# A change to a kernel

A Trainium2 kernel in raw Bass. Each change is traced through the code before it is run; then its result is given, and at the end why.

## The inputs

From the reference program:

~~~python
D_MODEL = 1024
BATCH = 1
SEQ = 256
DEPTH = 2
N_MEM = 256
HEAD_DIM = 64
MIX_WIDTH = D_MODEL
MEM_HEADS = 4
MEM_WIDTH = MEM_HEADS * HEAD_DIM
MAIN_WIDTH = MIX_WIDTH - MEM_WIDTH
SB_HEADS = MAIN_WIDTH // HEAD_DIM
CONV_WIDTH = 3
D_FF = -(-8 * D_MODEL // (3 * 256)) * 256
N_A_LAYERS = DEPTH // 2
N_B_LAYERS = DEPTH - N_A_LAYERS
BLOCK_Q = 128
EPS = 1e-6
DEPTH_2 = 1
GRID_W = 64
CTX_LEN = 256
N_MOD = 6
SGU_WIDTH = 1024
SGU_CHUNK = 128
SGU_GROUPS = 8
SGU_GROUP_DIM = SGU_WIDTH // SGU_GROUPS
GLA_HEADS = 4
GLA_KEY_DIM = D_MODEL // 2
GLA_VAL_DIM = D_MODEL
GLA_HEAD_K = GLA_KEY_DIM // GLA_HEADS
GLA_HEAD_V = GLA_VAL_DIM // GLA_HEADS
GLA_RANK = 16
GLA_GATE_NORMALIZER = 16.0
GLA_CHUNK = 64
D_FF_2 = 2816
CONV_K = 3
IN_SPLITS = (SGU_WIDTH, SGU_WIDTH, GLA_KEY_DIM, GLA_VAL_DIM, D_MODEL, D_MODEL, GLA_KEY_DIM, GLA_VAL_DIM, 2 * GLA_RANK)
D_IN = sum(IN_SPLITS)
OFF_KVG = sum(IN_SPLITS[:6])
_drawn_inputs = setup_inputs
def setup_inputs(seed=0):
    out = dict(first_inputs(seed))
    for name, value in second_inputs(seed + 1).items():
        if name != "x":
            out[name + "_2"] = value
    return out
def setup_inputs(seed=0):
    import zlib
    import numpy as np
    out = dict(_drawn_inputs(seed))
    spreads = {}
    factors = {'kv_norm': 17.176,
     'ffn_norm': 3.302,
     'mem_norm': 8.0,
     'final_norm': 2.761,
     'ctx_2': 3.027,
     'c_ctx_2': 4.365,
     'b_ada_2': 5.273,
     'sgu_ln_g_2': 26.73,
     'sgu_ln_b_2': 200.0,
     'sgu_b_2': 13.506,
     'gla_w2_2': 3.039,
     'gla_b2_2': 8.0,
     'gla_norm_g_2': 15.176,
     'ffn_conv_b_2': 64.0,
     'norm2_g_2': 5.302}
    for name, (base, spread) in spreads.items():
        noise = np.random.default_rng([zlib.crc32(name.encode()), seed]).standard_normal(out[name].shape)
        drawn = base * np.exp(spread * noise) if base else spread * noise
        out[name] = __import__('jax').numpy.asarray(drawn.astype(out[name].dtype))
    for name, factor in factors.items():
        out[name] = (out[name] * factor).astype(out[name].dtype)
    return out
~~~

## The kernel

This version passes the check below. Parts that the changes do not touch are left out, as marked.

~~~python
from contextlib import ExitStack, contextmanager
import numpy as np
import concourse.bass as bass
from concourse import mybir
P = 128
D = 1024
KC = D // P
T = 256
TT = T // P
FF = 2816
FC = FF // P
HD = 64
MAIN = 768
MC = MAIN // P
SBH = MAIN // HD
MEMH = 4
NMOD = 48
GH = 4
GCH = 64
GN = T // GCH
ROWS, COLS = 4, 64
RANK = 16
EPS = 1e-6
RING = 4
RAW = 6
# ... lines 26 to 28 left out
ACT = mybir.ActivationFunctionType
ALU = mybir.AluOpType
AX = mybir.AxisListType.X
EN = mybir.EngineType
ENGINES = [EN.PE, EN.Activation, EN.DVE, EN.Pool, EN.SP]
FFN_SLOTS = 3 * FC
N_SLOTS = (2 * (2 + 2) + 20 + KC + FFN_SLOTS + 12 + KC + KC + FFN_SLOTS + NMOD + 13
           + 8 + 8 + 1 + 4 + 4 + 8 + 8 + 8 + 8 + 3 * KC + FFN_SLOTS)
VEC_PARTS = [("mem_norm", 8), ("mix0", 8), ("mix1", 8), ("kv", 8), ("ffn0", 8), ("ffn1", 8), ("final", 8),
             ("norm1", 8), ("norm2", 8), ("final2", 8), ("conv", 3 * MC), ("b_ada", NMOD),
             ("gla_b2", 2 * GH), ("gla_g", 8), ("fconv", 9 * FC), ("fconv_b", FC), ("c", 16)]
VEC_AT, VEC_N = {}, 0
# ... lines 41 to 43 left out
class Mark:
    def __init__(self, counter, n, loop):
        self.counter, self.n, self.loop = counter, n, loop
    def value(self):
        if self.loop is None:
            return self.n
        per = self.loop.per.get(self.counter, 0)
        if self.loop.open:
            return self.n + self.loop.i * per
        return self.n + (self.loop.count - 1) * per
class Counter:
    def __init__(self, sem):
        self.sem, self.n, self.loop = sem, 0, None
    def after(self, instruction):
        instruction.then_inc(self.sem, 1)
        self.n += 1
        return Mark(self, self.n, self.loop)
    def last(self):
        return Mark(self, self.n, self.loop)
class Loop:
    def __init__(self, i, count, per):
        self.i, self.count, self.per, self.open = i, count, per, True
def wait(engine, *marks):
    for m in marks:
        if m is not None:
            engine.wait_ge(m.counter.sem, m.value())
def build(nc, stream, vec, xT, memT, ctxT, sq_consts, masks, scan_mask, sgu_bc, sgu_wT, gla_w2, out):
    pe, act, dve, pool, sp = nc.tensor, nc.scalar, nc.vector, nc.gpsimd, nc.sync
    with ExitStack() as ctx:
        def sb(name, shape, dt=F32):
            return ctx.enter_context(nc.sbuf_tensor(name, shape, dt))
        def sem(name):
            return ctx.enter_context(nc.semaphore(name))
# ... lines 77 to 79 left out
        X = sb("X", [P, KC, T])
        H = (sb("H_hi", [P, KC, T], F32R), sb("H_lo", [P, KC, T], F32R))
        Y = (sb("Y_hi", [P, KC, T], F32R), sb("Y_lo", [P, KC, T], F32R))
        SQ = sb("SQ", [P, KC, T])
        RS = sb("RS", [P, 2, T])
        G = (sb("G_hi", [P, T], F32R), sb("G_lo", [P, T], F32R))
        GF = sb("GF", [P, 2, T])
# ... lines 87 to 89 left out
        V = sb("V", [P, VEC_N])
        MOD = sb("MOD", [P, NMOD, 2])
        GS = sb("GS", [P, 3, KC])
        CW = sb("CW", [P, KC, P], F32R)
        ROWS4 = sb("ROWS4", [4, 512])
        EPS_COL = sb("EPS_COL", [P, 1])[:]
        CSF = sb("CSF", [P, KC, 2])
        small = sb("small", [P, 64])
        W2 = sb("W2", [P, 512])
        LR = sb("LR", [P, T])
        ARENA = sb("ARENA", [P, 24832])
        def area(at, *shape):
            n = int(np.prod(shape))
            assert at + n <= 24832
            v = ARENA[:, at:at + n]
            if len(shape) == 1:
                return v
            names = "abc"[:len(shape)]
            return v.rearrange(f"p ({' '.join(names)}) -> p {' '.join(names)}",
                               **{names[i]: shape[i] for i in range(1, len(shape))})
        PS = ctx.enter_context(nc.psum_tensor("PS", [P, 8, 512], F32))
# ... lines 111 to 114 left out
        hi, lo, used = Counter(sem("split_hi")), Counter(sem("split_lo")), Counter(sem("slot_used"))
        cP, cA, cD, cG = (Counter(sem(f"{e}_steps")) for e in ("pe", "act", "dve", "pool"))
        fetched = Counter(None)
        counters = [fetched, hi, lo, used, cP, cA, cD, cG]
        @contextmanager
        def loop(count, slots, act_steps, dve_steps, pool_steps=0):
            per = {fetched: slots, hi: slots, lo: slots, used: slots, cA: act_steps, cD: dve_steps,
                   cG: pool_steps}
            assert slots % RING == 0 and slots % RAW == 0
            start = [c.n for c in counters]
            with nc.Fori(0, count, engines=ENGINES) as i:
                this = Loop(i, count, per)
                for c in counters:
                    c.loop = this
                yield i
            this.open = False
            for c, n in zip(counters, start):
                c.loop = None
                assert c.n - n == per.get(c, 0), (c.sem, c.n - n, per.get(c, 0))
                c.n = n + count * per.get(c, 0)
        def load():
            n = fetched.n
            fetched.n += 1
            if n >= N_SLOTS:
                return
            this = lo.loop
            step = 0 if this is None else this.i * this.per[lo]
            if n >= RAW:
                sp.wait_ge(lo.sem, step + (n - RAW + 1))
            sp.dma_start(raw[n % RAW][:], stream[n] if this is None else
                         stream[bass.ds(step + n, 1)].rearrange("a p n -> (a p) n")).then_inc(loaded[n % RAW], 16)
        def refill():
            load()
            n = hi.n
            if n >= N_SLOTS:
                return
            r, q, this = n % RING, n % RAW, hi.loop
            step = 0 if this is None else this.i * this.per[hi]
            act.wait_ge(loaded[q], (0 if this is None else this.i * (16 * this.per[hi] // RAW))
                        + 16 * (n // RAW + 1))
            if n >= RING:
                act.wait_ge(used.sem, step + (n - RING + 1))
            m = hi.after(act.activation(w_hi[r][:], raw[q][:], ACT.Copy))
            wait(dve, m)
            lo.after(dve.tensor_tensor(w_lo[r][:], raw[q][:], w_hi[r][:], ALU.subtract))
        def slot():
            n = used.n
            pe.wait_ge(lo.sem, n + 1 + (0 if used.loop is None else used.loop.i * used.loop.per[used]))
            return n % RING
        free = {b: [] for b in range(8)}
        def claim(*banks):
            for b in banks:
                wait(pe, *free[b])
                free[b] = []
        def emptied(banks, *marks):
            for b in banks:
                free[b] = list(marks)
        def mm3(o, wh, wl, xh, xl, start, stop):
            pe.matmul(o, wh, xh, start=start, stop=False, skip_group_check=True)
            pe.matmul(o, wh, xl, start=False, stop=False, skip_group_check=True)
            return pe.matmul(o, wl, xh, start=False, stop=stop, skip_group_check=True)
        def mm(o, w, x, start=True, stop=True):
            return pe.matmul(o, w, x, start=start, stop=stop, skip_group_check=True)
        def tall_slot(o, h, ready=()):
            r = slot()
            for k in range(KC):
                if ready:
                    wait(pe, ready[k])
                w = slice(k * P, (k + 1) * P)
                last = mm3(o, w_hi[r][:, w], w_lo[r][:, w], h[0][:, k], h[1][:, k], k == 0, k == KC - 1)
            return used.after(last)
        def wide_slot(outs, h, width, part):
            r = slot()
            per = D // width
            for kk in range(per):
                k = part * per + kk
                w = slice(kk * width, (kk + 1) * width)
                for t, o in enumerate(outs):
                    tk = slice(t * P, (t + 1) * P)
                    mm(o, h[0][:, k, tk], w_hi[r][:, w], k == 0, False)
                    mm(o, h[1][:, k, tk], w_hi[r][:, w], False, False)
                    last = mm(o, h[0][:, k, tk], w_lo[r][:, w], False, k == KC - 1)
            return used.after(last)
        def gain(name, c):
            at = VEC_AT[name] + c
            return V[:, at:at + 1]
        def fence(*engines):
            for e in engines:
                wait(e, cA.last(), cD.last(), cG.last())
        def run(tasks):
            while tasks:
                try:
                    next(tasks[0])
                    return
                except StopIteration:
                    tasks.pop(0)
        def finish(tasks):
            while tasks:
                run(tasks)
        def project(count, h, evac, bg=None, ready=(), bg_steps=1, then=None):
            def one(i, straight):
                b = used.n % RING
# ... lines 217 to 239 left out
        def project_tokens(width, h, dst, banks, bg=None, bg_steps=1):
            claim(*banks)
            for part in range(KC * width // D):
                m = wide_slot([PS[:, b, 0:width] for b in banks], h, width, part)
                if part == KC * width // D - 1:
                    wait(act, m)
                    m = cA.after(act.activation(dst, PS[:, banks[0]:banks[1] + 1, 0:width], ACT.Copy))
                    emptied(banks, m)
                refill()
                for _ in range(bg_steps):
                    run(bg)
            return m
        def at_chunk(buf, i):
            if type(i) is int:
                return buf[:, i]
            return buf[:, bass.ds(i, 1)].rearrange("p a t -> p (a t)")
        def copy_out(buf, before=None):
            def evac(i, o, m):
                wait(act, m, before)
                return [cA.after(act.activation(at_chunk(buf, i), o, ACT.Copy))]
            evac.steps = (1, 0)
            return evac
        def split(src, dst, ready, shift=None, low=None):
            wait(act, ready)
            if shift is None:
                a = cA.after(act.activation(dst[0], src, ACT.Copy))
                if low is not None:
                    wait(pool, a, ready)
                    return cG.after(pool.tensor_tensor(dst[1], src, dst[0], ALU.subtract))
                wait(dve, a, ready)
                return cD.after(dve.tensor_tensor(dst[1], src, dst[0], ALU.subtract))
            a = cA.after(act.activation(dst[0], src, ACT.Identity, bias=shift))
            wait(dve, a, ready)
            return cD.after(dve.scalar_tensor_tensor(dst[1], src, shift, dst[0], ALU.add, ALU.subtract))
        def power(dst, src, scale, m):
            wait(act, m)
            m = cA.after(act.activation(dst, src, ACT.Ln, bias=EPS_COL, scale=scale))
            wait(act, m)
            return cA.after(act.activation(dst, dst, ACT.Exp, scale=-0.5))
        def squares(src, ready, at=SQ):
            marks = []
            for c in range(0, KC, 2):
                wait(act, *(ready[c:c + 2] if type(ready) is list else [ready]))
                m = cA.after(act.activation(at[:, c:c + 2], src[:, c:c + 2], ACT.Square))
                marks += [m, m]
            return marks
        def sum_squares(marks, b=4, at=SQ):
            claim(b)
            for k in range(KC):
                wait(pe, marks[k])
                last = mm(PS[:, b, 0:T], ONES, at[:, k], k == 0, k == KC - 1)
            return cP.after(last)
        def inverse_rms(m, dst, b=4):
            m = power(dst, PS[:, b, 0:T], 1.0 / D, m)
            emptied([b], m)
            return m
        def apply_norm(src, g, rs, m_rs, dst, shift=None, via=SQ):
            wait(dve, m_rs)
            marks, outs = [], []
            for c in range(KC + 1):
                if c < KC:
                    marks.append(cD.after(dve.scalar_tensor_tensor(via[:, c], src[:, c], g(c), rs,
                                                                   ALU.mult, ALU.mult)))
                if c:
                    k = c - 1
                    outs.append(split(via[:, k], (dst[0][:, k], dst[1][:, k]), marks[k], shift and shift(k),
                                      low="pool" if shift is None and k % 2 else None))
                yield
            return outs
        def whole(task, refills=0):
            left = KC + 1 - refills
            while True:
                left -= 1
                if refills and -refills <= left < 0:
                    refill()
                try:
                    next(task)
                except StopIteration as e:
                    return e.value
        def silu_set():
            act.preload_act_table(ACT.Silu)
        def exp_set():
            act.preload_act_table_set("natural_log_exp_and_others")
        MEM = area(0, KC, T)
# ... lines 324 to 327 left out
        for dst, src in ((mask_sb[:], masks), (scan_m[:], scan_mask), (W2[0:RANK, :], gla_w2[0]),
                         (W2[32:32 + RANK, :], gla_w2[1])):
            pool.dma_start(dst, src).then_inc(s_second, 16)
            n_second += 16
        IDENT, ONES, TRI = (consts[:, k * P:(k + 1) * P] for k in range(3))
        SEL = consts[0:4, 3 * P:]
# ... lines 334 to 349 left out
        sp.dma_start(X[:], xT).then_inc(s_x, 16)
        def modulation(g, rows=2, cols=3, held=False, bg=None):
            claim(rows)
            wait(pe, m_cw)
            for part in range(4):
# ... lines 355 to 363 left out
                if part < 3:
                    run(bg)
            def turn():
                wait(act, m, *mod_read[-1:])
                a = cA.after(act.activation(ROWS4[0:4, :], PS[0:4, rows, :], ACT.Copy))
# ... lines 369 to 385 left out
        KM = [area(19712 + 512 * l, 2, T) for l in range(2)]
        VM = [area(20736 + 512 * l, TT, 256) for l in range(2)]
# ... lines 388 to 390 left out
        dve.wait_ge(s_mem, 16)
        pool.wait_ge(s_mem, 16)
        mem_ready = apply_norm(MEM, lambda c: gain("mem_norm", c), RS[:, 0], m_rs, Y)
        mem_ready = whole(mem_ready)
        turn = modulation(1, rows=2, cols=3)
        next(turn)
        def first_norm():
            nonlocal h_ready
            wait(act, cD.last(), cG.last())
            act.wait_ge(s_x, 16)
            dve.wait_ge(s_x, 16)
            sq = squares(X, None)
            yield
            s = sum_squares(sq, 5)
            yield
            m_rs = inverse_rms(s, RS[:, 1], 5)
            yield
            h_ready = yield from apply_norm(X, lambda c: gain("mix0", c), RS[:, 1], m_rs, H)
        h_ready = None
        bg = [first_norm()]
# ... lines 411 to 415 left out
        finish(bg)
        def memory_attention(q, l, EX, PT, ready, bs, os, dst):
            wait(pe, ready)
            claim(*bs)
            for h in range(MEMH):
# ... lines 421 to 476 left out
        y_ready = [None] * KC
        def down(ready, first=False, final=False):
            r = slot()
            wait(pe, ready)
            for c in range(KC):
                w = slice(c * P, (c + 1) * P)
                last = mm3(PS[:, 4 + c // 2, (c % 2) * T:(c % 2 + 1) * T], w_hi[r][:, w], w_lo[r][:, w],
                           G[0][:], G[1][:], first and c % 2 == 0, final)
            return used.after(last)
        def hidden(d, after_down=None):
            wait(act, after_down)
            split(GF[:, 1], (G[0][:], G[1][:]), d)
        JB = 4
        def ffn(pair, ready, steps, last_loops=0, bg=None, tail=None):
            claim(0, 1, 2, 3)
            before = cD.last()
            hidden(pair(0, 0, before, ready))
            run(bg)
            claim(4, 5, 6, 7)
            before = cD.last()
            hidden(pair(1, 1, before, ()), down(before, first=True))
            refill()
            run(bg)
            loops = (FC - 2) // JB - last_loops
            with loop(loops, 3 * JB, JB * steps[0], JB * steps[1], JB * steps[2]) as i:
                for k in range(JB):
                    before = cD.last()
                    hidden(pair(i * JB + (2 + k), k % 2, before, ()), down(before))
                    refill()
            for j in range(2 + JB * loops, FC):
                before = cD.last()
                hidden(pair(j, j % 2, before, ()), down(before))
                refill()
                for _ in range(3):
                    run(tail)
            m = down(cD.last(), final=True)
            emptied(range(4), cA.last(), cD.last())
            refill()
            return m
        def swiglu_pair(j, parity, before, ready):
            gb, ub = 2 * parity, 2 * parity + 1
            m = tall_slot(PS[:, gb, 0:T], H, ready)
            wait(act, m, before)
            a = cA.after(act.activation(GF[:, 0], PS[:, gb, 0:T], ACT.Silu))
            refill()
            m = tall_slot(PS[:, ub, 0:T], H)
            wait(dve, m, a, before)
            d = cD.after(dve.tensor_tensor(GF[:, 1], PS[:, ub, 0:T], GF[:, 0], ALU.mult))
            refill()
            return d
        def add_down(m, scale=None):
            marks = []
            wait(dve, m)
            for c in range(0, KC, 2):
                b = 4 + c // 2
                if scale is None:
                    d = cD.after(dve.tensor_tensor(X[:, c:c + 2], PS[:, b].rearrange("p (a t) -> p a t", a=2),
                                                   X[:, c:c + 2], ALU.add))
                    marks += [d, d]
                else:
                    for k in (c, c + 1):
                        d = cD.after(dve.scalar_tensor_tensor(X[:, k], PS[:, b, (k % 2) * T:(k % 2 + 1) * T],
                                                              scale(k), X[:, k], ALU.mult, ALU.add))
                        marks.append(d)
                emptied([b], d)
            return marks
        class Residual:
            def __init__(self, scale=None):
                self.scale = scale
            def __call__(self, i, o, m):
                wait(dve, m)
                if self.scale is None:
                    d = cD.after(dve.tensor_tensor(X[:, i], o, X[:, i], ALU.add))
                else:
                    d = cD.after(dve.scalar_tensor_tensor(X[:, i], o, self.scale(i), X[:, i],
                                                          ALU.mult, ALU.add))
                self.added = d
                return [d]
            def square(self, i):
                wait(act, self.added)
                a = cA.after(act.activation(SQ[:, i], X[:, i], ACT.Square))
                wait(pool, a)
                if i:
                    wait(pool, self.sum)
                    a = cG.after(pool.tensor_tensor(SQ[:, 0], SQ[:, 0], SQ[:, i], ALU.add))
                self.sum = a
        def output_projection(y, ready, scale=None, bg=()):
            fence(act)
            res = Residual(scale)
            bg = list(bg)
            project(KC, y, res, bg, ready, then=res.square, bg_steps=1)
            finish(bg)
            claim(4)
            wait(pe, res.sum)
            return cP.after(mm(PS[:, 4, 0:T], ONES, SQ[:, 0]))
        QP = area(0, 2, T)
        CG = area(1024, MC, T)
        CU = area(5120, MC, T + 2)
        CV = area(6784, MC, T)
        m_pad = cD.after(dve.memset(CU[:, :, 0:2], 0.0))
        conv_ready = [None] * MC
        def tap3(t, c):
            at = VEC_AT["conv"] + t * MC + c
            return V[:, at:at + 1]
        def conv_input(i, o, m):
            wait(dve, m, c_ready[i])
            d = cD.after(dve.tensor_tensor(CU[:, i, 2:T + 2], o, CG[:, i], ALU.mult))
            cu_ready.append(d)
            return [d]
        def conv_taps(i):
            d = cu_ready[i]
            wait(act, d, m_pad)
            a = cA.after(act.activation(CV[:, i], CU[:, i, 0:T], ACT.Copy, scale=tap3(0, i)))
            wait(dve, a, d)
            for t in (1, 2):
                d = cD.after(dve.scalar_tensor_tensor(CV[:, i], CU[:, i, t:t + T], tap3(t, i), CV[:, i],
                                                      ALU.mult, ALU.add))
                if t == 1:
                    wait(dve, d)
            conv_ready[i] = d
        c_ready, cu_ready, gated = [], [], []
        def keep_c(i, o, m):
            wait(act, m)
            c_ready.append(cA.after(act.activation(CG[:, i], o, ACT.Copy)))
            return [c_ready[-1]]
        def gate_b(i, o, m):
            wait(dve, m, conv_ready[i])
            gated.append(cD.after(dve.tensor_tensor(CV[:, i], o, CV[:, i], ALU.mult)))
            return [gated[i]]
        def gated_split(i):
            y_ready[i] = split(CV[:, i], (Y[0][:, i], Y[1][:, i]), gated[i])
        fence(act)
        project(2, H, copy_out(QP), None, h_ready)
        bg = [memory_attention(QP, 0, area(8448, 8, T), area(10496, 4, 512), cA.last(),
                               (4, 5, 6, 7), (4, 5), Y)]
        project(MC, H, keep_c, bg)
        project(MC, H, conv_input, bg, then=conv_taps)
        project(MC, H, gate_b, bg, then=gated_split)
# ... lines 615 to 617 left out
        turn = modulation(2, rows=6, cols=7, held=True)
        ready = whole(apply_norm(X, lambda c: gain("ffn0", c), RS[:, 0], m_rs, H), 4)
# ... lines 620 to 623 left out
        KS = area(21760, MC, T)
        VS = area(23296, TT, MAIN)
        QB1 = area(0, KC, T)
        NB = 3 * P
        HG = 2
        NG = SBH // HG
        IN_FLIGHT = 3
        ZS = area(2048, IN_FLIGHT * HG, NB)
        LN = area(4352, IN_FLIGHT * HG, NB)
        AM = area(6656, SBH, NB)
        FMASK = area(11264, P)
        causal = mask_sb[:, 0]
        fence(pool)
        pool.wait_ge(s_second, n_second)
        m_am = cG.after(pool.memset(AM.bitcast(U32), 0))
        m_fm = cG.after(pool.tensor_copy(FMASK, causal))
        x_ready = add_down(m)
        sq = squares(X, x_ready)
        turn = modulation(3)
# ... lines 643 to 645 left out
        turn = modulation(4, rows=6, cols=7, held=True)
        h_ready = whole(apply_norm(X, lambda c: gain("mix1", c), RS[:, 0], m_rs, H), 4)
        next(turn)
        def kv_norm():
            nonlocal kv_ready
            fence(dve)
            kv_ready = yield from apply_norm(X, lambda c: gain("kv", c), RS[:, 0], m_rs, Y)
        fence(act)
        CTX, CSQ = area(15488, KC, T), area(17536, KC, T)
# ... lines 655 to 657 left out
        bg = [kv_norm()]
# ... lines 659 to 662 left out
        project(MC, H, copy_out(QB1), bg, bg_steps=2)
        m_q = cA.last()
        def in_flight(g):
            g = g % IN_FLIGHT
            return slice(g * HG, (g + 1) * HG)
# ... lines 668 to 764 left out
        def keep_k(i, o, m):
            wait(act, m)
            k_marks.append(cA.after(act.activation(KS[:, i], o, ACT.Copy)))
            return [k_marks[-1]]
# ... lines 769 to 771 left out
        project(MC, Y, keep_k, bg, kv_ready, bg_steps=2)
# ... lines 773 to 776 left out
        bg = [stick_output()]
        finish(bg)
        SH1, SC1, G1, SH2, SC2, G2 = (lambda c, b=0, k=k: MOD[:, 8 * k + c, b:b + 1] for k in range(6))
        def scaled_gain(i, k, b, name):
            at = VEC_AT[name]
            return cD.after(dve.scalar_tensor_tensor(GS[:, i], MOD[:, 8 * k:8 * k + 8, b], 1.0,
                                                     V[:, at:at + 8], ALU.add, ALU.mult))
# ... lines 784 to 801 left out
        def context_norm():
            nonlocal ctx_ready
            m_rs = m_ctx
            ctx_ready = yield from apply_norm(CTX, lambda c: GS[:, 0, c:c + 1], RS[:, 1], m_rs, Y,
                                              lambda c: SH1(c, 1), CSQ)
        m_ctx = ctx_ready = None
        fence(act)
        BC = area(20736, 3, D)
        WS = area(23808, KC, P)
# ... lines 811 to 814 left out
        turn = modulation(5, rows=6, cols=7, held=True)
        ready = whole(apply_norm(X, lambda c: gain("ffn1", c), RS[:, 0], m_rs, H), 4)
# ... lines 817 to 820 left out
        UB, VSB = area(0, KC, T), area(2048, TT, D)
        RB, GA = area(4096, KC, T), area(6144, KC, T)
        GB = area(8192, KC, T)
        KB, QB, VB = area(10240, GH, T), area(11264, GH, T), area(12288, TT, D)
        QD = area(14336, 2, GH, T)
        KI, KD = area(0, 2, GH, T), area(2048, 2, GH, T)
        CKI, CKD = area(6144, 2, GH, T), area(8192, 2, GH, T)
        ST = [area(at, 2 * GH, 256) for at in (16384, 18432, 0, 10240)]
        SC = KD
        LA = SQ[:].rearrange("p (d h) t -> p d h t", d=2)
        KDT = SQ[:].rearrange("p c (a t) -> p (c a) t", a=2)
        def lr_out(i, o, m):
            wait(act, m)
            return [cA.after(act.activation(LR[:], o, ACT.Copy))]
        def values(h, bg, steps=1):
            project_tokens(512, h, VB[:, :, 0:512], (0, 1), bg, steps)
            return project_tokens(512, h, VB[:, :, 512:1024], (2, 3), bg, steps)
# ... lines 838 to 849 left out
                marks.append(cD.after(dve.scalar_tensor_tensor(X[:, c], X[:, c], gain("final", c), RS[:, 0],
                                                               ALU.mult, ALU.mult)))
# ... lines 852 to 860 left out
        bg = [block1_end()]
        run(bg)
        project(1, Y, lr_out, bg, bg_steps=2)
        m_lr = cA.last()
        project(GH, Y, copy_out(KB), bg, bg_steps=2)
# ... lines 866 to 956 left out
        bg = [context_states()]
# ... lines 958 to 962 left out
        def spatial_gating():
# ... lines 964 to 997 left out
            for c in range(KC):
# ... lines 999 to 1012 left out
                for k in range(2):
                    m = cD.after(dve.tensor_tensor(
                        v4[:, k], PS[:, b, k * T:(k + 1) * T].rearrange("p (t q) -> p t q", t=TT),
                        bs[:, k].unsqueeze(1).to_broadcast([P, TT, P]), ALU.add))
                emptied([b], m)
                wait(dve, m)
# ... lines 1019 to 1022 left out
        bg = [spatial_gating()]
# ... lines 1024 to 1031 left out
        DEC = small[:, 32:64].rearrange("p (d h n) -> p d h n", d=2, h=GH)
        def linear_attention():
            fence(act)
            fence(dve)
            pool.wait_ge(s_second, n_second)
            m = yield from log_decays(KI, m_lr)
            for d in range(2):
                wait(dve, m)
                for hh in range(GH):
                    src, dst = KI[:, d, hh], LA[:, d, hh]
                    if d:
                        src, dst = src[:, ::-1], dst[:, ::-1]
                    m_la = cD.after(dve.tensor_tensor_scan(dst, scan_m[:], src, 0.0, ALU.mult, ALU.add))
                yield
            kds = []
            for d in range(2):
                e = 0 if d else GCH - 1
                b4 = LA[:, d].rearrange("p h (n t) -> p (h n) t", n=GN)
                k4 = KD[:, d].rearrange("p h (n t) -> p (h n) t", n=GN)
# ... lines 1051 to 1054 left out
                cA.after(act.activation(DEC[:, d].rearrange("p h n -> p (h n)"), b4[:, :, e], ACT.Exp,
                                        scale=1.0 / 16))
                kds.append(cA.after(act.activation(KD[:, d], KD[:, d], ACT.Exp, scale=1.0 / 16)))
                yield
            exps = []
            for d in range(2):
                cA.after(act.activation(QD[:, d], LA[:, d], ACT.Exp, scale=1.0 / 16))
                exps.append(cA.after(act.activation(KI[:, d], LA[:, d], ACT.Exp, scale=-1.0 / 16)))
                wait(dve, kds[d], m_kb)
                m_kd = cD.after(dve.tensor_tensor(KD[:, d], KD[:, d], KB, ALU.mult))
# ... lines 1065 to 1075 left out
            SCF = SC.rearrange("p d h (t c) -> p d (h t) c", t=TT)
            for d in range(2):
                bs = (4 + 2 * d, 5 + 2 * d)
                claim(*bs)
                for i in range(8):
                    tk = slice(i % 2 * P, (i % 2 + 1) * P)
# ... lines 1082 to 1090 left out
            wait(dve, m_sc)
            m_sc = cD.after(dve.tensor_tensor(SC[:, 0], SC[:, 0], SC[:, 1], ALU.add))
            wait(pe, m_t)
            wait(dve, cA.last())
            for n in range(GN - 1):
                m_st = None
                for i in range(2 * GH):
                    hh, d = i % GH, i // GH
                    b = 4 + i // 2
                    if i % 2 == 0:
                        claim(b)
                    cn = n if d == 0 else GN - 1 - n
                    t, o = cn // 2, GCH * (cn % 2)
                    last = mm(PS[:, b, (i % 2) * 256:(i % 2 + 1) * 256], KDT[o:o + GCH, i * TT + t],
                              VB[o:o + GCH, t, hh * 256:(hh + 1) * 256], i % 2 == 0, True)
                    if i % 2 == 0:
                        continue
                    m = cP.after(last)
                    wait(dve, m, states[n])
                    for k in (i - 1, i):
                        hh = k % GH
                        m_st = cD.after(dve.scalar_tensor_tensor(
                            ST[n + 1][:, k], ST[n][:, k], DEC[:, d, hh, cn:cn + 1],
                            PS[:, b, (k % 2) * 256:(k % 2 + 1) * 256], ALU.mult, ALU.add))
                    emptied([b], m_st)
                    if i % 4 == 3:
                        yield
                states.append(m_st)
            for hh in range(GH):
                b = 4 + hh
                claim(b)
                wait(pe, m_sc, *states[1:])
                for vc in range(2):
                    v = slice(hh * 256 + vc * P, hh * 256 + (vc + 1) * P)
                    for t in range(TT):
                        mm(PS[:, b, vc * T + t * P:vc * T + (t + 1) * P], VB[:, t, v],
                           SC[:, 0, hh, t * P:(t + 1) * P], vc == 0 and t == 0, False)
                    for d in range(2):
                        for n in range(GN):
                            cn = n if d == 0 else GN - 1 - n
                            last = mm(PS[:, b, vc * T + cn * GCH:vc * T + (cn + 1) * GCH],
                                      ST[n][:, d * GH + hh, vc * P:(vc + 1) * P],
                                      QD[:, d, hh, cn * GCH:(cn + 1) * GCH], False, True)
                m_o = cP.after(last)
                yield
# ... lines 1136 to 1142 left out
            for hh in range(GH):
                b = head_bank
                if hh % 2 == 0:
                    claim(b)
                wait(pe, msq)
                for vc in range(2):
                    last = mm(PS[:, b, (hh % 2) * T:(hh % 2 + 1) * T], ONES, SQ[:, 2 * hh + vc],
                              vc == 0, vc == 1)
                if hh % 2:
# ... lines 1152 to 1154 left out
                    yield
            wait(pool, m, silu_r[0])
            rg = []
            for hh in range(GH):
                two = slice(2 * hh, 2 * hh + 2)
                rg.append(cG.after(pool.tensor_tensor(RB[:, two], RB[:, two],
                                                      RS4[:, hh:hh + 1].to_broadcast([P, 2, T]), ALU.mult)))
            for hh in range(GH):
# ... lines 1163 to 1172 left out
        def ob_split(hh):
            two = slice(2 * hh, 2 * hh + 2)
            m = split(SQ[:, two], (H[0][:, two], H[1][:, two]), obs[hh])
            ob_ready.extend([m, m])
        states, obs, ob_ready, silu_r, head_bank = [None], [], [], [], 3
        def branch_a(i, o, m):
            wait(dve, m, sg)
            return [cD.after(dve.tensor_tensor(GA[:, i], o, GA[:, i], ALU.mult))]
        bg = [linear_attention()]
# ... lines 1182 to 1185 left out
        m = cA.after(act.activation(GB, RB, ACT.Sigmoid))
        exp_set()
        wait(dve, m)
        for c in range(KC):
            m = cD.after(dve.scalar_tensor_tensor(RB[:, c], RB[:, c], gain("gla_g", c), GB[:, c],
                                                  ALU.mult, ALU.mult))
        silu_r.append(m)
        wait(act, m)
        project(KC, H, copy_out(GB), bg)
        m_gb = cA.last()
        for g in (6, 7, 8, 9):
            turn = modulation(g, bg=bg)
            run(bg)
            whole(turn)
        project(KC, Y, branch_a, bg, y_ready)
        m_a = cD.last()
        finish(bg)
        turn = modulation(10)
        next(turn)
        wait(act, m_gb)
        sgb = cA.after(act.activation(GB, GB, ACT.Sigmoid))
        exp_set()
        whole(turn)
        wait(dve, cD.last())
        scaled_gain(2, 4, 0, "norm2")
        m_gs = cD.last()
        def branch_b(i, o, m):
            wait(dve, m, sgb)
            d = cD.after(dve.tensor_tensor(GB[:, i], o, GB[:, i], ALU.mult))
            wait(dve, d, m_a)
            e = cD.after(dve.tensor_tensor(GB[:, i], GA[:, i], GB[:, i], ALU.add))
            merged.append(e)
            return [d]
        def merged_split(i):
            y_ready[i] = split(GB[:, i], (Y[0][:, i], Y[1][:, i]), merged[i])
        merged = []
        project(KC, H, branch_b, [], ob_ready, then=merged_split)
        s = output_projection(Y, y_ready, scale=lambda c: G1(c))
        wait(dve, m_gs)
        wait(act, m_gs)
        m_rs = inverse_rms(s, RS[:, 0])
        turn = modulation(11, rows=6, cols=7, held=True)
        ready = whole(apply_norm(X, lambda c: GS[:, 2, c:c + 1], RS[:, 0], m_rs, H, lambda c: SH2(c)), 4)
        next(turn)
        IMG = area(0, ROWS + 2, COLS + 2)
        ACC = area(512, 2, ROWS, COLS)
        fence(dve)
        cD.after(dve.memset(IMG, 0.0))
        act.preload_act_table(ACT.Gelu)
        def column(name, j):
            at = VEC_AT[name]
            return V[:, at + j:at + j + 1] if type(j) is int else V[:, bass.ds(j + at, 1)]
        def tap(t, j):
            return column("fconv", j + t * FC)
        def conv_pair(j, parity, before, ready):
            gb, vb = 2 * parity, 2 * parity + 1
            m = tall_slot(PS[:, gb, 0:T], H, ready)
            wait(act, m, before)
            img = PS[:, gb, 0:T].rearrange("p (r c) -> p r c", r=ROWS)
            a0 = cA.after(act.activation(IMG[:, 1:ROWS + 1, 1:COLS + 1], img, ACT.Copy))
            a1 = cA.after(act.activation(ACC[:, 0], img, ACT.Identity, bias=column("fconv_b", j),
                                         scale=tap(4, j)))
            refill()
            wait(act, a0)
            a2 = cA.after(act.activation(ACC[:, 1], IMG[:, 0:ROWS, 0:COLS], ACT.Copy, scale=tap(0, j)))
            wait(dve, a0, a1)
            d = [a1, a2]
            for n, t in enumerate((1, 2, 3, 5, 6, 7, 8)):
                r0, c0 = t // 3, t % 3
                k = n % 2
                wait(dve, d[k])
                d[k] = cD.after(dve.scalar_tensor_tensor(ACC[:, k], IMG[:, r0:r0 + ROWS, c0:c0 + COLS],
                                                         tap(t, j), ACC[:, k], ALU.mult, ALU.add))
            wait(pool, *d)
            g = cG.after(pool.tensor_tensor(ACC[:, 0], ACC[:, 0], ACC[:, 1], ALU.add))
            m = tall_slot(PS[:, vb, 0:T], H)
            refill()
            wait(act, g)
            a = cA.after(act.activation(GF[:, 0], ACC[:, 0].rearrange("p r c -> p (r c)"), ACT.Gelu))
            wait(dve, m, a)
            return cD.after(dve.tensor_tensor(GF[:, 1], PS[:, vb, 0:T], GF[:, 0], ALU.mult))
        m = ffn(conv_pair, ready, (5, 9, 1), last_loops=1, bg=[turn])
        exp_set()
        x_ready = add_down(m, scale=lambda c: G2(c))
        assert used.n == hi.n == N_SLOTS, (used.n, hi.n, N_SLOTS)
        s = sum_squares(squares(X, x_ready))
        m_rs = inverse_rms(s, RS[:, 0])
        wait(dve, m_rs)
        OUT = area(0, KC, T)
        for c in range(KC):
            m = cD.after(dve.scalar_tensor_tensor(OUT[:, c], X[:, c], gain("final2", c), RS[:, 0],
                                                  ALU.mult, ALU.mult))
            if c % 4 == 3:
                wait(sp, m)
                sp.dma_start(out[:, c - 3:c + 1], OUT[:, c - 3:c + 1]).then_inc(s_out, 16)
        sp.wait_ge(s_out, 2 * 16)
def _tall(w, first, count):
    return w[:, first * P:(first + count) * P].reshape(KC, P, count, P).transpose(2, 1, 0, 3).reshape(count, P, D)
def _wide(w, first, width):
    per = D // width
    return w[:, first:first + width].reshape(KC // per, per, P, width).transpose(0, 2, 1, 3) \
        .reshape(KC // per, P, D)
def _ffn(gate, up, down):
    g, u, d = _tall(gate, 0, FC), _tall(up, 0, FC), down.reshape(FC, P, D)
    parts = [g[0:1], u[0:1]]
    for j in range(1, FC):
        parts += [g[j:j + 1], u[j:j + 1], d[j - 1:j]]
    return parts + [d[FC - 1:]]
def _fm(a):
    return np.ascontiguousarray(a.T.reshape(-1, P, a.shape[0]).transpose(1, 0, 2))
def _cols(v):
    v = v.reshape(-1, v.shape[-1])
    return v.reshape(v.shape[0], -1, P).transpose(2, 0, 1).reshape(P, -1)
def layout(i):
    w_ada = i["w_ada_2"][0]
    ada = [_wide(w_ada, g * 512, 512) for g in range(NMOD // 4)]
    a_in, w_in, kv, b_in = i["a_in"][0], i["w_in_2"][0], i["w_kv_shared"], i["b_in"][0]
    at = np.cumsum([0, 8, 8, 4, 8, 8, 8, 4, 8])
    u, vs, q, r, ga, gb, k, v, lr_at = (int(a) for a in at)
    wlr = np.zeros((D, P), np.float32)
    wlr[:, 0:RANK] = w_in[:, lr_at * P:lr_at * P + RANK]
    wlr[:, 32:32 + RANK] = w_in[:, lr_at * P + RANK:lr_at * P + 2 * RANK]
    lr = _tall(wlr, 0, 1)
    mkv = i["w_mem_kv"]
    values = [_wide(w_in, v * P, 512), _wide(w_in, v * P + 512, 512)]
    up = i["ffn_w_up_2"][0]
    parts = [ada[0], ada[1]]
    for l in range(2):
        parts += [_tall(mkv[l], 0, 2), _wide(mkv[l], 256, 256)]
    parts += [_tall(a_in, 18, 2), _tall(a_in, 6, 12), _tall(a_in, 0, 6), _tall(i["w_o"][0], 0, KC), ada[2]]
    parts += _ffn(i["w_gate"][0], i["w_up"][0], i["w_down"][0])
    parts += [ada[3], ada[4], _tall(b_in, MC, 2), _tall(b_in, 0, MC), _tall(kv, 0, MC), _wide(kv, MAIN, 512),
              _wide(kv, MAIN + 512, 256), _tall(i["w_o"][1], 0, KC), ada[5]]
    parts += _ffn(i["w_gate"][1], i["w_up"][1], i["w_down"][1])
    parts += [lr, _tall(w_in, k, 4)] + values
    parts += [_tall(w_in, u, 8), _wide(w_in, vs * P, 512), _wide(w_in, vs * P + 512, 512)]
    parts += [lr, _tall(w_in, k, 4), _tall(w_in, q, 4)] + values
    parts += [_tall(w_in, r, 24), *ada[6:10], _tall(i["w_br_a_2"][0], 0, KC), ada[10]]
    parts += [_tall(i[n][0], 0, KC) for n in ("w_br_b_2", "w_o_2")]
    parts += [ada[11]]
    parts += _ffn(up[:, :FF], up[:, FF:], i["ffn_w_down_2"][0])
    stream = np.concatenate(parts)
    assert stream.shape == (N_SLOTS, P, D), stream.shape
    c2 = np.stack([i["c_2"][0], i["c_ctx_2"]])
    vec = {
        "mem_norm": _cols(i["mem_norm"]), "mix0": _cols(i["mix_norm"][0]), "mix1": _cols(i["mix_norm"][1]),
        "kv": _cols(i["kv_norm"]), "ffn0": _cols(i["ffn_norm"][0]), "ffn1": _cols(i["ffn_norm"][1]),
        "final": _cols(i["final_norm"]), "norm1": _cols(i["norm1_g_2"]), "norm2": _cols(i["norm2_g_2"]),
        "final2": _cols(i["final_norm_g_2"]), "conv": _cols(i["conv_w"][0]), "b_ada": _cols(i["b_ada_2"]),
        "gla_b2": _cols(i["gla_b2_2"][0]), "gla_g": _cols(i["gla_norm_g_2"]),
        "fconv": _cols(i["ffn_conv_w_2"][0].reshape(9, FF)), "fconv_b": _cols(i["ffn_conv_b_2"]),
        "c": c2.reshape(2, KC, P).transpose(2, 1, 0).reshape(P, 16),
    }
    vec = np.ascontiguousarray(np.concatenate([vec[n] for n, _ in VEC_PARTS], axis=1))
    a, b = np.arange(P)[:, None], np.arange(P)[None, :]
    consts = np.concatenate([a == b, a + b >= 0, a >= b, a % 2 == b[:, :2]], axis=1).astype(np.float32)
    same = a // GCH == b // GCH
    masks = np.stack([a < b, same & (a <= b), same & (a >= b)], axis=1).astype(np.uint32)
    scan = np.broadcast_to((np.arange(T) % GCH != 0).astype(np.float32), (P, T)).copy()
    bc = np.stack([i["sgu_ln_g_2"][0], i["sgu_ln_b_2"][0], i["sgu_b_2"][0].reshape(D)])
    w2 = i["gla_w2_2"][0]
    return {
        "stream": stream, "vec": vec, "xT": _fm(i["x"][0]), "memT": _fm(i["mem"][0]), "ctxT": _fm(i["ctx_2"][0]),
        "sq_consts": consts, "masks": masks, "scan_mask": scan,
        "sgu_bc": np.ascontiguousarray(np.broadcast_to(bc, (P, 3, D))),
        "sgu_wT": np.ascontiguousarray(i["sgu_w_2"][0].transpose(2, 0, 1)),
        "gla_w2": np.ascontiguousarray(w2),
    }
def kernel(**inputs):
    import concourse.bacc as bacc
    from concourse.bass_utils import run_bass_kernel_spmd
    arrays = layout({k: np.asarray(v) for k, v in inputs.items()})
    nc = bacc.Bacc("TRN2", target_bir_lowering=False, num_devices=1, dynamic_dma_scratch_size=1024)
    args = [nc.dram_tensor(k, a.shape, mybir.dt.from_np(a.dtype), kind="ExternalInput").ap()
            for k, a in arrays.items()]
    out = nc.dram_tensor("outT", (P, KC, T), F32, kind="ExternalOutput").ap()
    build(nc, *args, out)
    r = run_bass_kernel_spmd(nc, [arrays], core_ids=[0])
    got = r.results[0]["outT"]
    return np.ascontiguousarray(got.transpose(2, 1, 0).reshape(1, T, D))
~~~

## The check

Each version is built for the chip and then run in the instruction-level simulator with its race detector on. The run must end, and the outputs must be finite and agree with the reference within bounds. A version can fail by a data race, a semaphore race, a deadlock, NaN or inf, wrong values, a read of memory that it has not written, or a refusal by the build. The simulator fills memory that was never written with NaN and refuses most reads of bytes that still belong to an earlier tile.

## Change 1, to the kernel above

~~~diff
--- before.py
+++ after.py
@@ -1228,7 +1228,7 @@
         ready = whole(apply_norm(X, lambda c: GS[:, 2, c:c + 1], RS[:, 0], m_rs, H, lambda c: SH2(c)), 4)
         next(turn)
         IMG = area(0, ROWS + 2, COLS + 2)
-        ACC = area(512, 2, ROWS, COLS)
+        ACC = area(512, 4, ROWS, COLS)
         fence(dve)
         cD.after(dve.memset(IMG, 0.0))
         act.preload_act_table(ACT.Gelu)
@@ -1237,34 +1237,67 @@
             return V[:, at + j:at + j + 1] if type(j) is int else V[:, bass.ds(j + at, 1)]
         def tap(t, j):
             return column("fconv", j + t * FC)
-        def conv_pair(j, parity, before, ready):
-            gb, vb = 2 * parity, 2 * parity + 1
-            m = tall_slot(PS[:, gb, 0:T], H, ready)
-            wait(act, m, before)
-            img = PS[:, gb, 0:T].rearrange("p (r c) -> p r c", r=ROWS)
+        def conv_gate(j, parity, ready=()):
+            b = 2 * parity
+            m = tall_slot(PS[:, b, 0:T], H, ready)
+            wait(act, m, cD.last(), cA.last())
+            img = PS[:, b, 0:T].rearrange("p (r c) -> p r c", r=ROWS)
             a0 = cA.after(act.activation(IMG[:, 1:ROWS + 1, 1:COLS + 1], img, ACT.Copy))
-            a1 = cA.after(act.activation(ACC[:, 0], img, ACT.Identity, bias=column("fconv_b", j),
+            a1 = cA.after(act.activation(ACC[:, b], img, ACT.Identity, bias=column("fconv_b", j),
                                          scale=tap(4, j)))
-            refill()
             wait(act, a0)
-            a2 = cA.after(act.activation(ACC[:, 1], IMG[:, 0:ROWS, 0:COLS], ACT.Copy, scale=tap(0, j)))
-            wait(dve, a0, a1)
-            d = [a1, a2]
+            a2 = cA.after(act.activation(ACC[:, b + 1], IMG[:, 0:ROWS, 0:COLS], ACT.Copy, scale=tap(0, j)))
+            return a1, a2
+        def conv_taps(j, parity, firsts):
+            b = 2 * parity
+            d = list(firsts)
             for n, t in enumerate((1, 2, 3, 5, 6, 7, 8)):
                 r0, c0 = t // 3, t % 3
                 k = n % 2
                 wait(dve, d[k])
-                d[k] = cD.after(dve.scalar_tensor_tensor(ACC[:, k], IMG[:, r0:r0 + ROWS, c0:c0 + COLS],
-                                                         tap(t, j), ACC[:, k], ALU.mult, ALU.add))
+                d[k] = cD.after(dve.scalar_tensor_tensor(ACC[:, b + k], IMG[:, r0:r0 + ROWS, c0:c0 + COLS],
+                                                         tap(t, j), ACC[:, b + k], ALU.mult, ALU.add))
             wait(pool, *d)
-            g = cG.after(pool.tensor_tensor(ACC[:, 0], ACC[:, 0], ACC[:, 1], ALU.add))
-            m = tall_slot(PS[:, vb, 0:T], H)
+            cG.after(pool.tensor_tensor(ACC[:, b], ACC[:, b], ACC[:, b + 1], ALU.add))
+        def conv_value(parity, m_up, m_acc, before):
+            b = 2 * parity
+            wait(act, m_acc, before)
+            a = cA.after(act.activation(GF[:, 0], ACC[:, b].rearrange("p r c -> p (r c)"), ACT.Gelu))
+            wait(dve, a, m_up, before)
+            return cD.after(dve.tensor_tensor(GF[:, 1], PS[:, b + 1, 0:T], GF[:, 0], ALU.mult))
+        def conv_block(j, parity, ready=(), value=True, after=True, first=False):
+            before, m_up, m_acc = cD.last(), used.last(), cG.last()
+            firsts = conv_gate(j, parity, ready)
+            d = conv_value(1 - parity, m_up, m_acc, before) if value else None
             refill()
-            wait(act, g)
-            a = cA.after(act.activation(GF[:, 0], ACC[:, 0].rearrange("p r c -> p (r c)"), ACT.Gelu))
-            wait(dve, m, a)
-            return cD.after(dve.tensor_tensor(GF[:, 1], PS[:, vb, 0:T], GF[:, 0], ALU.mult))
-        m = ffn(conv_pair, ready, (5, 9, 1), last_loops=1, bg=[turn])
+            conv_taps(j, parity, firsts)
+            tall_slot(PS[:, 2 * parity + 1, 0:T], H)
+            refill()
+            m = down(before, first=first) if after else None
+            if value:
+                hidden(d, m)
+            if after:
+                refill()
+        claim(0, 1, 2, 3)
+        conv_block(0, 0, ready, value=False, after=False)
+        run([turn])
+        claim(4, 5, 6, 7)
+        conv_block(1, 1, after=False)
+        conv_block(2, 0, first=True)
+        conv_block(3, 1)
+        loops = (FC - 4) // JB
+        with loop(loops, 3 * JB, 5 * JB, 9 * JB, JB) as i:
+            for k in range(JB):
+                conv_block(i * JB + (4 + k), k % 2)
+        for j in range(4 + JB * loops, FC):
+            conv_block(j, j % 2)
+        before, m_up, m_acc = cD.last(), used.last(), cG.last()
+        d = conv_value((FC - 1) % 2, m_up, m_acc, before)
+        m = down(before)
+        refill()
+        hidden(d, m)
+        m = down(cD.last(), final=True)
+        refill()
         exp_set()
         x_ready = add_down(m, scale=lambda c: G2(c))
         assert used.n == hi.n == N_SLOTS, (used.n, hi.n, N_SLOTS)
@@ -1291,6 +1324,12 @@
     for j in range(1, FC):
         parts += [g[j:j + 1], u[j:j + 1], d[j - 1:j]]
     return parts + [d[FC - 1:]]
+def _conv_ffn(gate, up, down):
+    g, u, d = _tall(gate, 0, FC), _tall(up, 0, FC), down.reshape(FC, P, D)
+    parts = [g[0:1], u[0:1], g[1:2], u[1:2]]
+    for j in range(2, FC):
+        parts += [g[j:j + 1], u[j:j + 1], d[j - 2:j - 1]]
+    return parts + [d[FC - 2:]]
 def _fm(a):
     return np.ascontiguousarray(a.T.reshape(-1, P, a.shape[0]).transpose(1, 0, 2))
 def _cols(v):
@@ -1323,7 +1362,7 @@
     parts += [_tall(w_in, r, 24), *ada[6:10], _tall(i["w_br_a_2"][0], 0, KC), ada[10]]
     parts += [_tall(i[n][0], 0, KC) for n in ("w_br_b_2", "w_o_2")]
     parts += [ada[11]]
-    parts += _ffn(up[:, :FF], up[:, FF:], i["ffn_w_down_2"][0])
+    parts += _conv_ffn(up[:, :FF], up[:, FF:], i["ffn_w_down_2"][0])
     stream = np.concatenate(parts)
     assert stream.shape == (N_SLOTS, P, D), stream.shape
     c2 = np.stack([i["c_2"][0], i["c_ctx_2"]])
~~~

### Trace

1. Hunks in order.
 - `ACC` grows from `area(512, 2, ROWS, COLS)` to four planes, columns 512 to 1536 of the arena.
 - `conv_pair` is split into `conv_gate` (banks 0/2, IMG, ACC), `conv_taps` (DVE and pool on ACC), `conv_value` (GF, banks 1/3) and `conv_block`.
 - The call of `ffn(conv_pair, ...)` becomes inline claims, blocks 0 to 3, a loop, a tail, and a drained end. Counters touched: hi, lo, used, cA, cD, cG, fetched.
 - `_conv_ffn` gives a new slot order, and `layout` uses it.

2. Does the stream match the consumption? The layout is g0,u0,g1,u1, then g_j,u_j,d_{j-2} for j=2..21, then d20,d21: 4+60+2 = 66 = 3·FC. Blocks 0 and 1 use two slots each, blocks 2..21 use three, and the end uses two. At block 2 `down` takes d0 while G holds pair 0, which block 1 wrote through `hidden(d, None)`. At block 21 it takes d19. The end takes d20 and then d21 after `hidden(d, m)`. Order and contents agree.

3. Refills: 2+2+20·3+2 = 66, one per slot. The loop has (22-4)//4 = 4 trips, j=4..19, and blocks 20 and 21 follow. Per block the ACT steps are a0, a1, a2, Gelu and split = 5; DVE has value, split and seven taps = 9; pool has 1. These match `5 * JB, 9 * JB, JB`, and 12 slots divide by RING and RAW. Marks made by `last()` inside the loop scale with `i`, so the first block of a trip refers to the previous trip's end.

4. IMG: does a0 of block j overwrite data still read by taps j-1? `wait(act, m, cD.last(), cA.last())` covers all seven taps and the old a2. Block 0 also gets the memset through cD. Tap n=0 waits for a1's count, which needs a0's increment too.

5. ACC: block j writes planes b and b+1, last used by pair j-2. That pair's Gelu ran in block j-1 after `wait(act, m_acc, before)`, so the pool add is finished, and cA.last() covers the Gelu. The larger span 1024..1536 overlays old attention state whose PE readers precede the projections that ACT has already awaited.

6. GF and G: Gelu writes GF[:,0] after `before`, which covers the previous DVE value. GF[:,1] is rewritten after Gelu's mark, later than the previous split's ACT copy. G is rewritten after `wait(act, after_down)`. `down(before)` awaits the earlier split. These are ordered.

7. Gate banks 0/2: block j+1's gate reuses the bank of j-1. PE has passed `down(before)` of block j, and `before` includes taps j-1, which follow a0 and a1 of j-1. Ordered from block 3 on. Block 2's gate has no earlier `down`; it has only `slot()`, examined in step 9.

8. Up banks 1/3: the reader of u_j is now `conv_value` in block j+1, one block later than before. The next writer of that bank is the up projection of block j+2. What orders them? `down(before)` in block j+1 uses a mark taken at the start of that block, before the value multiply, so it does not. The remaining PE wait is `pe.wait_ge(lo.sem, n + 1 ...)`. `conv_value` precedes the first `refill()` in the block, so the DVE lo split of that refill follows the multiply on a queue the Trainium skill's PSUM page calls strict FIFO.

9. This depends on how far hi runs ahead. The start-up fill is in a part left out. The ring has four slots, `used` is awaited only from n = RING, and held modulation consumes four slots with four refills afterwards, which suggests a lead of four. Steady state, block j starting at slot s: the first refill fills s+4, which is the up slot of block j+1. That wait covers the multiply of block j, so the steady loop is ordered.

10. The first trips differ, because blocks 0 and 1 use only two slots. Count from the FFN's first slot: g0=0, u0=1, g1=2, u1=3, g2=4, u2=5, d0=6. With slots 0..3 filled, block 0's refills fill 4 and 5, and block 1's fill 6 and 7. Value 0, which reads bank 1, is issued in block 1 before refill 6. The up projection of block 2 writes bank 1 and waits only for slot 5, whose lo split comes after taps 0 and before value 0.

11. Does another line close it? PE order is gate 1, up 1, gate 2, up 2, and only then `wait(pe, ready)` inside `down`. `claim(4, 5, 6, 7)` carries marks older than block 1. Gate 2 waits for slot 4, also filled in block 0; its refill follows a0 and a1 on ACT, so bank 0 is ordered, but bank 1 is not. Nothing printed makes PE's up 2 follow DVE's read of `PS[:, 1, 0:T]`. The PSUM page says a PE write and a DVE read of one bank and quadrant need a semaphore. The old code had `down(before, first=True)` in pair 1, which ordered value 0; `after=False` removes that wait. With a lead of three, slot 5 would be filled after value 0 and the gap would close.

12. The loop's end: eight slots remain, where the old version left thirteen. Loads inside the loop test only the static `n >= N_SLOTS`. If the raw loads ran more than eight ahead of `used`, the last trip would index past the stream. The prefetch depth is left out, so this is only possible.

13. `run([turn])` runs once where `ffn` ran twice; the turn's body is left out, but the old claim of banks 6 and 7 after the first run suggests it had already let them go.

14. Ranking: the unordered bank 1 reuse between value 0 and up 2 comes first, before the loop, on every schedule if the lead is four. The load overrun of step 12, only possible, ranks after it. The forecast is a data race on PSUM bank 1, tempered by the unprinted fill depth.

Verdict before the run: it fails with a data race (chance of passing: 33 in 100).

### Result

The version failed with a data race.

~~~text
PsumBankConflict: PSUM bank conflict (core 0): PE WRITE(PS) and the earlier DVE READ(PS) both use PSUM bank 1, partitions 0-31, and nothing orders them: the earlier instruction is DVE instruction #883 and engine PE is only synchronized with DVE instructions through #882.
Prior Instruction I-10580 : DVE TensorTensor wait:S[dve_steps]>=538 out=[dt.float32@GF_set+256:[[512, 128], [1, 256]]] in=[dt.float32@PS_set+512:[[4096, 128], [1, 256]], dt.float32@GF_set:[[512, 128], [1, 256]]] op=AluOpType.mult  update:S[dve_steps]++1
Current Instruction I-10706 :  PE Matmult wait:S[split_lo]>=344 out=[dt.float32@PS_set+512:[[4096, 128], [1, 256]]] in=[dt.float32r@H_hi_set:[[2048, 128], [1, 256]], dt.float32r@w_hi3_set:[[1024, 128], [1, 128]]] start_tensor_calc=True stop_tensor_calc=False tile_size=(128, 128) tile_position=(0, 0) 
~~~

## Trying a fix

Steps 10 and 11 found it: DVE #883 is value 0 reading bank 1; the PE write awaiting `split_lo` 344 is up 2, slot 343. PE needs `before` there, which covers every earlier value. Step 12's possible load overrun is guarded against too, by one fewer trip.

~~~diff
--- before.py
+++ after.py
@@ -1272,4 +1272,5 @@
             refill()
             conv_taps(j, parity, firsts)
+            wait(pe, before)
             tall_slot(PS[:, 2 * parity + 1, 0:T], H)
             refill()
@@ -1286,5 +1287,5 @@
         conv_block(2, 0, first=True)
         conv_block(3, 1)
-        loops = (FC - 4) // JB
+        loops = (FC - 4) // JB - 1
         with loop(loops, 3 * JB, 5 * JB, 9 * JB, JB) as i:
             for k in range(JB):
~~~

The mark `before` is taken after the previous block's value and taps, so each up projection follows the last reader of its bank. Those taps never need the present up projection, so no cycle arises. Three trips end at slot 384 of 404, leaving twenty slots for the loads that run ahead; the tail runs blocks 16 to 21 straight. The per-trip counts are unchanged. The remaining risk is the unprinted body of `turn`, run once, or another hidden fault. Chance of passing: 85 in 100.

The patched version passed the check.

The pass confirms the added wait. The patched version was not run on a chip. The wait cures the fault, but the steady loop that step 9 found ordered now also holds each up projection for the previous block's taps and split, giving up that overlap. A wait in block 2 alone is another place. "covers every earlier value" is too wide: `before` omits the value issued in its own block, which reads the other up bank and so needs no wait there. The dropped trip rests on a guess at the left-out prefetch depth and is unproven.

## Why change 1 failed

Accesses by two engines to one bank and quadrant must be ordered by semaphores, directly or through a chain of waits; the message says that nothing orders these two. In the passing kernel `down(before, first=True)` in pair 1 made PE wait for pair 0's multiply and split. A chip's result would be spoiled if they overlap: the page measures `PSUM_COLLISION` and wrong data; a matmul that lands first would also overwrite what value 0 needs.

The trace in hindsight. The forecast was right. Step 10 decided it, with step 11 ruling out the other PE waits. Step 9 guessed a lead of four because the start-up fill is left out; "only synchronized with DVE instructions through #882" fits that lead, since a lead of three would put slot 343's split after value 0. That settles the condition in steps 11 and 14. Step 7 refers the gate of block 2 to step 9, but it is step 11 that examines it. Step 12's load overrun stays open: the failing run reported only the bank conflict, and the patched version runs one trip fewer. Step 13 leaned on the unprinted `turn` body; its single run passes in the patched version.

To carry over. When a software pipeline delays a PSUM read by one stage, check the steady loop and the prologue blocks that skip a stage: ask which PE wait covers that read before the bank is rewritten, and count whether a prefetched slot's semaphore can be met before the read.
